# A change to a kernel

A Trainium2 kernel in Tile. Each change is traced through the code before it is run; then its result is given, and at the end why.

## The inputs

From the reference program:

~~~python
D_MODEL = 1024
BATCH = 1
SEQ = 256
DEPTH = 2
CHUNK = 64
Q_BLOCK = 128
D_FF = 2816
NORM_EPS = 1e-6
A_HEADS = 4
A_QK_DIM = 64
A_V_DIM = 2 * A_QK_DIM
A_WIDTH = A_HEADS * A_V_DIM
A_COLS = 3 * A_WIDTH
B_HEAD_DIM = 64
B_WIDTH = D_MODEL - A_WIDTH
B_HEADS = B_WIDTH // B_HEAD_DIM
B_DECAY_RANK = 64
B_A_RANK = 64
B_GATE_RANK = 128
B_VRES_RANK = 32
B_LN_EPS = 64e-5
B_COLS = 3 * B_WIDTH + B_DECAY_RANK + B_A_RANK + B_GATE_RANK
B_SPLITS = [B_WIDTH, 2 * B_WIDTH, 3 * B_WIDTH, 3 * B_WIDTH + B_DECAY_RANK,
            3 * B_WIDTH + B_DECAY_RANK + B_A_RANK]
EVEN_IN = A_COLS + B_COLS
C_HEADS = 4
C_QK_DIM = D_MODEL // C_HEADS
C_V_DIM = 2 * C_QK_DIM
C_QK_WIDTH = C_HEADS * C_QK_DIM
C_V_WIDTH = C_HEADS * C_V_DIM
ODD_IN = 2 * C_QK_WIDTH + 2 * C_V_WIDTH
N_EVEN = (DEPTH + 1) // 2
N_ODD = DEPTH // 2
kernel_name = 'hybrid_diffattn_rwkv7_retention_macaron'
~~~

The reference program's inputs, by name, type and shape:

~~~text
x: float32 [1, 256, 1024]
norms: float32 [2, 6, 1024]
ffn_wgu: float32 [2, 2, 1024, 5632]
ffn_wd: float32 [2, 2, 2816, 1024]
even_w_in: float32 [1, 1024, 3328]
even_w_out: float32 [1, 1024, 1024]
diff_lam: float32 [1, 4, 64]
diff_subln: float32 [1, 128]
rwkv_mu: float32 [1, 1792]
rwkv_vec: float32 [1, 7, 512]
rwkv_w_up: float32 [1, 64, 512]
rwkv_a_up: float32 [1, 64, 512]
rwkv_g_up: float32 [1, 128, 512]
rwkv_v0: float32 [0, 512]
rwkv_v_down: float32 [0, 512, 32]
rwkv_v_up: float32 [0, 32, 512]
odd_w_in: float32 [1, 1024, 6144]
odd_w_out: float32 [1, 2048, 1024]
~~~

## The kernel

This version passes the check below. Parts that the changes do not touch are left out, as marked.

~~~python
import math
from contextlib import ExitStack
import numpy as np
import concourse.bass as bass
import concourse.tile as tile
from concourse import mybir
F32 = mybir.dt.float32
F32R = mybir.dt.float32r
BF16 = mybir.dt.bfloat16
AF = mybir.ActivationFunctionType
ALU = mybir.AluOpType
AX = mybir.AxisListType
PSUM = bass.MemoryType.PSUM
P = 128
# ... lines 15 to 18 left out
EPS = 1e-6
# ... lines 20 to 24 left out
NRAW0, FIRST = 12, 56
CONSTANTS = 40
# ... lines 27 to 42 stand in the diff
    at, n = {}, 0
    for name, w in spec:
        at[name] = (n, n + w)
        n += w
    return at, n
C0, C0_N = _columns([("ident", 128)])
# ... lines 49 to 54 left out
PR, PR_N = _columns(
# ... lines 56 to 86 left out
def _layout(inputs):
    a = {n: np.asarray(v) for n, v in inputs.items()}
    f = np.float32
    def cols(w, k_tiles=4):
        k, n = w.shape
        return w.reshape(-1, k_tiles, P, n).transpose(0, 2, 1, 3).reshape(-1, P, k_tiles * n)
    def ffn(l, j, i):
# ... lines 94 to 98 left out
        dn = cols(a["ffn_wd"][l, j], 2)
        out = []
        for c in range(NCH):
            out += [gu[c, 0], gu[c, 1]]
            if c:
                out.append(dn[c - 1])
        return out + [dn[NCH - 1]]
    def even():
        w, out = a["even_w_in"][0], []
        b0 = 1536
        at = {"k": b0 + 512, "r": b0, "v": b0 + 1024, "q2": 0, "k2": 512, "v2": 1024}
        for c in EVEN_ORDER:
            if c == "low":
                out += list(cols(w[:, b0 + 1536 :], 8))
            elif c in ("q2", "k2"):
# ... lines 114 to 120 stand in the diff
        def ch(c):
            return list(cols(w[:, c : c + 512]))
        def head(c):
            return list(cols(w[:, c : c + 256], 8))
        for h in range(4):
            out += ch(2048 + h * 512) + ch(4096 + h * 512)
            if h:
                out += wo[2 * h - 2 : 2 * h]
# ... lines 129 to 131 left out
        return out + wo[6:8]
    units = []
    for i, (kind, l, j) in enumerate(PLAN):
        units += ffn(l, j, i) if kind == "ffn" else even() if kind == "even" else odd()
# ... lines 136 to 145 left out
    s, _ = PR["mu_s"]
# ... lines 147 to 152 left out
    s, _ = PR["r_k"]
# ... lines 154 to 175 left out
class Trunk:
# ... lines 177 to 185 left out
        self.even_cm = tc.tile_pool(name="even", bufs=1)
        self.even_p = self.even_cm.__enter__()
        self.first_cm = tc.tile_pool(name="first", bufs=NRAW0)
        self.first_p = self.first_cm.__enter__()
        c0 = self.sb.tile([P, P + PR_N], F32, name="c0")
        self.ident, self.par = c0[:, :P], c0[:, P:]
# ... lines 192 to 202 left out
        self.pos = [0, 0]
# ... lines 204 to 210 left out
    def hx(self, b):
        return self.sb.tile([P, 512], F32R, tag=f"hx{b}", name="hx", bufs=2)
    def small(self, n, name, bufs=4):
        return self.sb.tile([P, n], F32, tag=name, name=name, bufs=bufs)
    def ps(self, tag, name="ps"):
        return self.ps_p.tile([P, 512], F32, tag=tag, name=name)
    def tp(self, name="tp"):
        return self.ps("tp", name)
# ... lines 219 to 226 left out
    def pump(self):
        nc = self.nc
        at = min(self.pos)
        lim = min(2 * self.n_units, 2 * at + (NW if at > 5 else 6))
        while self.n_split < lim:
# ... lines 232 to 236 left out
                r = (self.first_p if i < FIRST else self.raw_p).tile([P, 1024], F32, tag="raw", name="raw")
# ... lines 238 to 245 left out
            r = self.raws.pop(i)
            h = self.w_p.tile([P, 1024], F32R, tag="wh", name="wh")
            l = self.w_p.tile([P, 1024], F32R, tag="wl", name="wl")
            n = 512 if i < SPLIT else 1024
            for c in range(0, 1024, n):
                c = slice(c, c + n)
                nc.scalar.copy(out=h[:, c], in_=r[:, c])
# ... lines 253 to 259 stand in the diff
        k0 = 0 if first else 8 - n
        mm = self.nc.tensor.matmul
        for i in range(n):
            h, l = w[2 * i // n]
            c = slice(i % (n // 2) * width, (i % (n // 2) + 1) * width)
            kt = k0 + i
# ... lines 266 to 271 stand in the diff
        mm = self.nc.tensor.matmul
        for n in range(2):
            for t in range(2):
                wh, wl = w[t]
                c = slice(n * 512, n * 512 + 512)
# ... lines 277 to 283 stand in the diff
            o = ps[:, t * 256 : t * 256 + 256]
            for kt in range(8):
                h, l = w[kt // 4]
                c = slice(kt % 4 * 256 + t * P, kt % 4 * 256 + t * P + P)
# ... lines 288 to 293 stand in the diff
        mm = self.nc.tensor.matmul
        for kt in range(8):
            h, l = w[kt // 4]
            c = slice(kt % 4 * 256 + t * P, kt % 4 * 256 + t * P + P)
            both = self.xp[:, kt].rearrange("p a b t -> p (a b t)")
            mm(ps, lhsT=h[:, c], rhs=both, start=kt == 0, stop=False)
            mm(ps[:, :256], lhsT=l[:, c], rhs=both[:, :256], start=False, stop=kt == 7)
        return ps
    def joined(self, u, out):
        for t in range(2):
            ps = self.proj_parts(u, t)
# ... lines 305 to 316 stand in the diff
            nc.vector.tensor_tensor(out=hl, in0=tp[:, :256], in1=hh.bitcast(F32), op=ALU.subtract)
        else:
            nc.scalar.mul(out=hh, in_=tp[:, :256], mul=g)
            nc.vector.scalar_tensor_tensor(
                out=hl, in0=tp[:, :256], scalar=g, in1=hh.bitcast(F32), op0=ALU.mult, op1=ALU.subtract
            )
        return [v.rearrange("p (a t) -> p a t", a=2) for v in (hh, hl)]
    def power(self, v, eps, n=1, name="rs"):
        s = self.small(n, "pw_in")
        r = self.small(n, name, bufs=6)
# ... lines 327 to 343 left out
    def pre_(self, b, gi):
        nc, x = self.nc, self.x[b]
        xh, xl = self.xh[:, :, b], self.xl[:, :, b]
        for q in range(2):
            tp = self.tp()
            for i in range(4):
                kt = q * 4 + i
                nc.tensor.transpose(tp[:, i * P : (i + 1) * P], x[:, kt * P : (kt + 1) * P], self.ident)
            for i in range(4):
                kt = q * 4 + i
# ... lines 354 to 368 left out
        tp = self.tp()[:, :P]
        self.nc.tensor.matmul(tp, lhsT=rw, rhs=self.ident, start=True, stop=True)
        self.nc.scalar.copy(out=self.rsb[:, b], in_=tp)
# ... lines 372 to 377 left out
    def post(self, b, acc, gi, half, rs=None):
        with self.tc.high_priority(LIFT_POST):
            self.post_(b, acc, gi, half, rs)
    def post_(self, b, acc, gi, half, rs):
# ... lines 382 to 394 left out
        rs = self.power2(ss, EPS * s * s, "rsp")
# ... lines 396 to 400 left out
    def ffn(self, b, u, l, j):
# ... lines 402 to 405 left out
        xT, rs = self.pre(b, gi), None
        acc = None
        hT, h = {}, {}
        def turn(c):
            hT[c] = self.turn(b, h.pop(c).rearrange("p (a t) -> p a t", a=2))
        for c in range(NCH + 1):
            if c == 3:
                self.gpost(gi)
            if c < NCH and not c0 <= c < c1:
# ... lines 415 to 417 left out
                if rs is None:
                    rs = self.rstd(b)
# ... lines 420 to 434 left out
            elif c < NCH:
                if b == 0:
                    while 1 not in J:
                        yield "wait"
# ... lines 439 to 463 left out
            if acc is None:
                acc = [self.ps(f"ac{b}") for _ in range(2)]
# ... lines 466 to 478 left out
    def odd(self, b, u, l, j):
        nc, mx, S = self.nc, self.mix, self.shared
        gi = l * 3 + 1
        xT, rs = self.pre(b, gi), None
# ... lines 483 to 489 left out
        acc = None
        ms, hT = {}, {}
        def chunk():
# ... lines 493 to 496 left out
            if rs is None:
                rs = self.rstd(b)
# ... lines 499 to 502 left out
        def value(h, ps):
# ... lines 504 to 524 left out
        def turn(h, i):
            hT[h, i] = self.turn(b, ms[h].rearrange("p (a t) -> p a t", t=P)[:, 2 * i : 2 * i + 2])
        def out(h):
            nonlocal u, acc
            if acc is None:
                acc = [self.ps(f"ac{b}") for _ in range(2)]
# ... lines 531 to 538 left out
        for ps in chunk():
# ... lines 540 to 545 left out
        for ps in chunk():
            yield
        gate(0, ps)
        for c in range(2):
            for n in "qk":
                for h in (2 * c, 2 * c + 1):
                    if b == 0:
                        while "in1" not in S:
                            yield "wait"
# ... lines 555 to 590 left out
    def even(self, b, u, l, j):
        nc, mx, io = self.nc, self.mix, self.io
        gi = l * 3 + 1
        xT, rs = self.pre(b, gi), None
        self.gpost(gi)
        S = self.shared
# ... lines 597 to 609 left out
        def last_cols(parts):
            at = 0
            while at < len(parts):
# ... lines 613 to 616 left out
                at = to
        def shifted(parts, name):
            zm = T2("zm", 516).rearrange("p (a t) -> p a t", a=4)
            if b:
                first = S[f"last_{name}"]
            else:
                last = S[f"last_{name}"] = mx.tile([P, 4], F32, name=f"last_{name}")
                if name == "s":
                    V.memset(last, 0.0)
            n = len(parts)
            if b:
                V.tensor_copy(out=zm[:, :n, 0], in_=first[:, :n])
            else:
                V.memset(zm[:, :n, 0], 0.0)
            for src, mu, omu, dst, i in parts:
                r = src.shape[0]
                nc.scalar.mul(out=zm[:r, i, 1:], in_=src, mul=mu)
                V.scalar_tensor_tensor(
                    out=dst, in0=src, scalar=omu, in1=zm[:r, i, :P], op0=ALU.mult, op1=ALU.add
                )
            if not b:
                for r, c in last_cols(parts):
                    V.tensor_copy(out=last[:r, c], in_=zm[:r, c, P])
# ... lines 640 to 645 stand in the diff
                [
                    (tp[:, i * P : (i + 1) * P], self.col(mu, i), om[:, om_at + i : om_at + i + 1], d[:, i], i)
                    for i in range(4)
# ... lines 649 to 661 stand in the diff
            nc.tensor.transpose(tp[:, 2 * P : 3 * P], z[:, 128:256], self.ident)
            low = T2("low")[:, : 3 * P].rearrange("p (a t) -> p a t", a=3)
            shifted(
                [
                    (tp[:64, 0:P], self.col("mu_s", 0, 64), om[:64, 8:9], low[:64, 0], 0),
                    (tp[:64, P : 2 * P], self.col("mu_s", 1, 64), om[:64, 9:10], low[:64, 1], 1),
                    (tp[:, 2 * P : 3 * P], self.col("mu_s", 2), om[:, 10:11], low[:, 2], 2),
# ... lines 669 to 671 left out
            nc.scalar.activation(out=low[:64, 0], in_=low[:64, 0], func=AF.Tanh)
            V.memset(low[64:65, 0:2], 1.0)
# ... lines 674 to 691 stand in the diff
            self.row(mu, R_MUV, 512)
            nc.gpsimd.dma_start(out=zs[1:], in_=z[: P - 1])
# ... lines 694 to 698 left out
            v = mx.tile([P, 512], F32, tag=f"rv{b}", name="rv")
# ... lines 700 to 703 left out
        def keys(i, ps):
            rsb = self.rsb.rearrange("p b t -> p (b t)")[:, None, :].to_broadcast([P, 2, 256])
            V.tensor_tensor(
                out=kT[:, 2 * i : 2 * i + 2], in0=ps.rearrange("p (a t) -> p a t", a=2), in1=rsb, op=ALU.mult
            )
        def queries(i, ps):
            if i == 0:
                for n in range(2):
                    S[f"qT{n}"] = self.hx(n).bitcast(F32).rearrange("p (a t) -> p a t", a=4)
            p = ps.rearrange("p (a b t) -> p a b t", a=2, b=2)
            for h in (2 * i, 2 * i + 1):
                for n in range(2):
                    nc.scalar.mul(out=S[f"qT{n}"][:, h], in_=p[:, h % 2, n], mul=0.125 * 4.0 ** (h + 1))
        def values(ps):
# ... lines 718 to 788 stand in the diff
            yield
    def even_constants(self):
# ... lines 791 to 796 left out
    def even_setup(self):
        nc, mx, S = self.nc, self.mix, self.shared
        V = nc.vector
        S.update(self.constants)
        om = mx.tile([P, 20], F32, name="om")
        for name, at, n in (("mu_k", 0, 4), ("mu_r", 4, 4), ("mu_s", 8, 3)):
            s = PR[name][0]
            V.tensor_scalar(
                out=om[:, at : at + n], in0=self.par[:, s : s + n], scalar1=-1.0, scalar2=1.0, op0=ALU.mult, op1=ALU.add
# ... lines 806 to 825 left out
        nl = mx.tile([P, 1], F32, name="nl")
# ... lines 827 to 830 left out
    def attention(self, b, qT, kT, rs):
        nc, mx, S = self.nc, self.mix, self.shared
        V, A, mm = nc.vector, nc.scalar, nc.tensor.matmul
        n, H = (b + 1) * P, 4 >> b
        d0 = CE["dist"][0] + 256 - n
        dist = S["ce"][:, None, d0 : d0 + n].to_broadcast([P, H, n])
        nsl = CE["nsl"][0]
        ss = self.small(4, "ss4", 2)
# ... lines 839 to 844 stand in the diff
                    r = slice(m * 64, m * 64 + 64)
                    mm(sp[m][:, i], lhsT=qT[r, h, :], rhs=kT[r, h, :n], start=True, stop=True)
            s = mx.tile([P, 2, H, n], F32, tag="s", name="s")
            for m in range(2):
                V.scalar_tensor_tensor(
                    out=s[:, m], in0=sp[m], scalar=rs[:, 0:1], in1=dist, op0=ALU.mult, op1=ALU.add
                )
            mxv = self.small(8, "mx", 2)[:, : 2 * H].rearrange("p (m h) -> p m h", m=2)
            V.tensor_reduce(out=mxv, in_=s, axis=AX.X, op=ALU.max)
            slopes = S["ce"][:, None, nsl + h0 : nsl + h0 + H].to_broadcast([P, 2, H])
            V.tensor_tensor(out=mxv, in0=mxv, in1=slopes, op=ALU.mult)
            sm = self.small(8, "sm", 2)[:, : 2 * H].rearrange("p (m h) -> p m h", m=2)
            for m in range(2):
                for i, h in enumerate(heads):
                    A.activation(
# ... lines 860 to 862 left out
            ri = self.small(8, "ri", 2)[:, : 2 * H].rearrange("p (m h) -> p m h", m=2)
            V.reciprocal(out=ri, in_=sm)
            V.tensor_tensor(out=ri[:, 1], in0=ri[:, 1], in1=S["nl"].to_broadcast([P, H]), op=ALU.mult)
            for i in range(H):
                A.mul(out=s[:, 1, i], in_=s[:, 1, i], mul=ri[:, 1, i : i + 1])
                V.scalar_tensor_tensor(
# ... lines 869 to 877 stand in the diff
                    c = (i * (b + 1) + k) * P
# ... lines 879 to 884 stand in the diff
                    mm(
                        op[:, i * P : (i + 1) * P], lhsT=pT[:, i, k], rhs=S[f"av{k}"][:, h * P : (h + 1) * P],
                        start=k == 0, stop=k == b,
                    )
# ... lines 889 to 900 stand in the diff
        ce = lambda name: S["ce"][:, CE[name][0] : CE[name][1]]
        om = S["om"]
        ar = mx.tile([P, 4, 2, P], F32, tag=f"ar{b}", name="ar")
        be = mx.tile([P, 4, P], F32, tag=f"be{b}", name="be")
        ka = mx.tile([P, 4, P], F32, tag=f"ka{b}", name="ka")
# ... lines 906 to 913 stand in the diff
                mm(pc[:, i], lhsT=th[:, t * P : (t + 1) * P], rhs=ce("ucum"), start=True, stop=True)
            w = mx.tile([P, 2, 2, P + 1], F32, tag="w", name="w")
            wx, wi = w[:, 0], w[:, 1]
            A.activation(out=wx, in_=pc, func=AF.Exp, scale=-KW)
            A.activation(out=wi, in_=pc, func=AF.Exp, scale=KW)
            kk = self.t2("kk")[:, : 2 * P].rearrange("p (a t) -> p a t", a=2)
            for i in range(2):
                t = 2 * g + i
                A.mul(out=kk[:, i], in_=fk[:, t], mul=self.col("k_k", t))
            V.scalar_tensor_tensor(out=be[:, T], in0=ta[:, T], scalar=1.0, in1=kk, op0=ALU.add, op1=ALU.mult)
            V.tensor_tensor(out=be[:, T], in0=be[:, T], in1=wi[:, :, 1:], op=ALU.mult)
            V.tensor_tensor(out=ar[:, T, 0], in0=kk, in1=wx[:, :, :P], op=ALU.mult)
            for i in range(2):
                t = 2 * g + i
                A.activation(
                    out=ta[:, t], in_=ta[:, t], func=AF.Identity, scale=om[:, 11 + t : 12 + t],
                    bias=om[:, 15 + t : 16 + t],
                )
            V.tensor_tensor(out=ta[:, T], in0=ta[:, T], in1=fk[:, T], op=ALU.mult)
            V.tensor_tensor(out=ka[:, T], in0=ta[:, T], in1=wi[:, :, 1:], op=ALU.mult)
            V.tensor_tensor(out=ar[:, T, 1], in0=fr[:, T], in1=wx[:, :, 1:], op=ALU.mult)
            nc.gpsimd.tensor_tensor(out=fr[:, T], in0=fr[:, T], in1=ta[:, T], op=ALU.mult)
# ... lines 936 to 941 stand in the diff
                mm(pn[:, 0, i], lhsT=kk[:, i], rhs=S["ce"][:, t : t + 2 * WIDE], start=True, stop=True)
                mm(pn[:, 1, i], lhsT=fr[:, 2 * g + i], rhs=self.par[:, s : s + 2 * WIDE], start=True, stop=True)
            n4 = lambda v: v.rearrange("p (i c) -> p i c", i=2)
            n = nd[:, 4 * g : 4 * g + 4]
# ... lines 946 to 951 stand in the diff
        V, G, A, mm = nc.vector, nc.gpsimd, nc.scalar, nc.tensor.matmul
        ce = lambda name: S["ce"][:, CE[name][0] : CE[name][1]]
        ac = lambda name: self.ps(f"ac{1 - b}", name)
        if b == 0:
            work = mx.tile([P, 4, 8, 64], F32, tag="work", name="work")
            nt, xy, XP, nf = (work[:, i] for i in range(4))
        else:
            nt, xy, XP, nf, s0 = (mx.tile([P, 8, 64], F32, tag=t, name="work") for t in ("th", "ta", "fk", "fr", "w"))
        h8 = lambda ap: ap.rearrange("p (h c) -> p h c", c=64)
        h32 = lambda ap: ap.rearrange("p (h c) -> p h c", c=32)
        pair = lambda name, n: [ac(name)[:, : 4 * n].rearrange("p (h c) -> p h c", h=4) for _ in range(2)]
        m32 = lambda name: ce(name)[:, None, :].to_broadcast([P, 8, 32])
        bc = lambda ap: ap[:, :, None].to_broadcast([ap.shape[0], ap.shape[1], 64])
        lo, hi = slice(0, 64), slice(64, 128)
        halves = (lo, hi)
        Q = [slice(32 * q, 32 * q + 32) for q in range(4)]
        vh = lambda h: S[f"v{b}"][:, h * 64 : h * 64 + 64]
        heads = [(h, halves[h % 2], h // 2) for h in range(8)]
        ar, be, ka, ends, nd, bon = F
        xy = xy.rearrange("p h c -> p (h c)")
        xx, yy = h32(xy[:, :256]), h32(xy[:, 256:])
        pp = XP[:, :, :32]
        Y = mx.tile([P, 8, P], F32, name=f"inv{b}")
# ... lines 975 to 977 left out
        G.memset(XP[Q[0], :, 32:], 0.0)
        pl = pair("pl", 64)
        for h, r, i in heads:
            for c in halves:
# ... lines 982 to 988 stand in the diff
                mm(px[Q[q], h], lhsT=nt[Q[q], h, Q[q % 2]], rhs=self.ident[Q[q], Q[q]], start=True, stop=True)
# ... lines 990 to 1009 stand in the diff
                mm(p1[Q[q + 1], h], lhsT=nt[Q[q], h, 32:], rhs=xx[Q[q], h], start=True, stop=True)
# ... lines 1011 to 1016 stand in the diff
                mm(p2[Q[q], h], lhsT=pp[Q[q + 1], h], rhs=yy[Q[q + 1], h], start=True, stop=True)
        for h in range(8):
            mm(po[Q[1], h], lhsT=yy[Q[1], h], rhs=pp[Q[1], h], start=True, stop=True)
        G.tensor_copy(out=XP[Q[1], :, 32:], in_=xx[Q[1]])
        A.copy(out=XP[Q[1], :, :32], in_=po[Q[1]])
        A.copy(out=Y[Q[0], :, Q[1]], in_=p2[Q[0]])
# ... lines 1023 to 1043 stand in the diff
            return t
        p = pair("pm", P)
# ... lines 1046 to 1054 stand in the diff
                yield
            sc = self.small(4, "sc", 2)
# ... lines 1057 to 1062 stand in the diff
            mm(pr[:, h], lhsT=mt[h % 2][:, i], rhs=vh(h), start=True, stop=not b)
# ... lines 1064 to 1092 stand in the diff
            p = pair("pk", P)
            for n, src in enumerate((ka, be)):
# ... lines 1095 to 1100 stand in the diff
                mm(o, lhsT=gt[h % 2][:, i - 2 * g], rhs=vh(h), start=True, stop=False)
                if b:
# ... lines 1103 to 1109 stand in the diff
        G.tensor_tensor(out=bv, in0=h8(S[f"v{b}"]), in1=bc(bon), op=ALU.mult)
        G.tensor_tensor(out=bv, in0=bv, in1=h8(lb), op=ALU.add)
        mean = self.small(8, "mean", 2)
        V.tensor_reduce(out=mean, in_=yc, axis=AX.X, op=ALU.add)
        V.tensor_scalar(out=mean, in0=mean, scalar1=1.0 / 64, scalar2=None, op0=ALU.mult)
        V.tensor_tensor(out=yc, in0=yc, in1=bc(mean), op=ALU.subtract)
        A.activation(out=sq, in_=yc, func=AF.Square, scale=0.125)
# ... lines 1117 to 1119 left out
        V.tensor_tensor(out=yc, in0=yc, in1=bc(r8), op=ALU.mult)
        V.tensor_tensor(out=yc, in0=yc, in1=h8(lw), op=ALU.mult)
        V.tensor_tensor(out=yc, in0=yc, in1=bv, op=ALU.add)
# ... lines 1123 to 1130 stand in the diff
            yield from getattr(self, kind)(b, u, l, j)
            u += SIZES[kind]
# ... lines 1133 to 1151 stand in the diff
            bounds[n] = s[0]
            n += SIZES[s[0]]
        ends = {n: None}
        for at in bounds:
            if at:
                ends[at] = None
# ... lines 1158 to 1165 stand in the diff
            if done[b] or waits[b]:
                return False
            if b == 1:
                return pos[1] < pos[0] or done[0]
            ahead = pos[0] - pos[1]
            if pos[0] in ends and pos[0] not in after_even and ahead:
# ... lines 1172 to 1190 stand in the diff
                    if self.first_p is not None:
                        self.first_cm.__exit__(None, None, None)
                        self.first_p = None
# ... lines 1194 to 1207 stand in the diff
                        self.even_cm.__exit__(None, None, None)
                        self.even_p = None
            except StopIteration:
                done[b] = True
# ... lines 1212 to 1215 left out
def kernel(**inputs):
    import concourse.bacc as _bacc
    from concourse.bass_utils import run_bass_kernel_spmd as _run
    arrays = {f"in_{n}_dram": v for n, v in _layout(inputs).items()}
    nc = _bacc.Bacc("TRN2", target_bir_lowering=False, num_devices=1)
    io = {
        n[3:-5]: nc.dram_tensor(n, v.shape, mybir.dt.from_np(v.dtype), kind="ExternalInput").ap()
        for n, v in arrays.items()
# ... lines 1224 to 1229 left out
~~~

## The check

Each version is built for the chip and then run in the instruction-level simulator with its race detector on. The run must end, and the outputs must be finite and agree with the reference within bounds. A version can fail by a data race, a semaphore race, a deadlock, NaN or inf, wrong values, a read of memory that it has not written, or a refusal by the build. The simulator fills memory that was never written with NaN and refuses most reads of bytes that still belong to an earlier tile. Tile gives a tile its slot at its first write; tiles of one tag take their slots in the order in which the code first writes them, while other ready work may be reordered; a deadlock over slots is found when the kernel is built.

## Change 1, to the kernel above

~~~diff
--- before.py
+++ after.py
@@ -27,16 +27,13 @@
 LAG = 3
 LAG0 = (6, 12)
 WIDE = 16
-LAGS = {"even": (7, 10, 2)}
 LIFT_PRE, LIFT_POST = 300, 100
 X = (0, 1, 2)
 SPLIT = 6
 JOINT = {None: (2, 11), 0: (1, 11)}
-LIFT = (200, 600, 600)
-RATE = (1, 1, 1.15)
-LANES = (2, 1, 0)
+LIFT = 600
 U_FFN, U_EVEN, U_ODD = 3 * NCH, 17, 32
-EVEN_ORDER = ("k", "r", "low", "q2", "k2", "v", "v2")
+EVEN_ORDER = ("k", "r", "low", "v", "q2", "k2", "v2")
 PLAN = [("ffn", 0, 0), ("even", 0, 0), ("ffn", 0, 1), ("ffn", 1, 0), ("odd", 1, 0), ("ffn", 1, 1)]
 SIZES = {"ffn": U_FFN, "even": U_EVEN, "odd": U_ODD}
 def _columns(spec):
@@ -114,7 +111,8 @@
                 out += [cols(w[:, i : i + 256], 8)[0] for i in (at[c], at[c] + 256)]
             else:
                 out += list(cols(w[:, at[c] : at[c] + 512]))
-        return out + list(cols(a["even_w_out"][0], 2))
+        wo = list(cols(a["even_w_out"][0], 2))
+        return out + wo[2:] + wo[:2]
     def odd():
         w, out = a["odd_w_in"][0], []
         wo = list(cols(a["odd_w_out"][0], 2))
@@ -253,7 +251,10 @@
                 nc.vector.tensor_tensor(out=l[:, c], in0=r[:, c], in1=h[:, c].bitcast(F32), op=ALU.subtract)
             self.split.setdefault(i // 2, []).append((h, l))
             self.n_split += 1
-    def proj(self, ps, u, first, last, xT, width=512):
+    def proj(self, *a):
+        for _ in self.proj_slices(*a):
+            pass
+    def proj_slices(self, ps, u, first, last, xT, width=512):
         w = self.split[u]
         xh, xl = xT
         n = 2048 // width
@@ -266,6 +267,8 @@
             mm(ps[:, :width], lhsT=xh[:, kt, :], rhs=h[:, c], start=first and i == 0, stop=False)
             mm(ps[:, :width], lhsT=xh[:, kt, :], rhs=l[:, c], start=False, stop=False)
             mm(ps[:, :width], lhsT=xl[:, kt, :], rhs=h[:, c], start=False, stop=last and i == n - 1)
+            if i == n // 2 - 1:
+                yield "slice", 1.4
     def outp(self, acc, u, hT, first, last):
         w = self.split[u]
         hh, hl = hT
@@ -277,7 +280,7 @@
                 mm(acc[n], lhsT=hh[:, t], rhs=wh[:, c], start=first and t == 0, stop=False)
                 mm(acc[n], lhsT=hh[:, t], rhs=wl[:, c], start=False, stop=False)
                 mm(acc[n], lhsT=hl[:, t], rhs=wh[:, c], start=False, stop=last and t == 1)
-    def proj_features(self, ps, u):
+    def features_slices(self, ps, u):
         w, xh, xl = self.split[u], self.xh, self.xl
         mm = self.nc.tensor.matmul
         for t in range(2):
@@ -288,6 +291,8 @@
                 mm(o, lhsT=h[:, c], rhs=xh[:, kt], start=kt == 0, stop=False)
                 mm(o, lhsT=h[:, c], rhs=xl[:, kt], start=False, stop=False)
                 mm(o, lhsT=l[:, c], rhs=xh[:, kt], start=False, stop=kt == 7)
+                if kt == 3 or (kt == 7 and not t):
+                    yield "slice", 1.4
     def proj_parts(self, u, t):
         ps = self.ps("mm")
         w = self.split[u]
@@ -305,12 +310,12 @@
             o = out[:, t * 256 : t * 256 + 256]
             self.nc.scalar.copy(out=o, in_=ps[:, 256:])
             self.nc.vector.tensor_tensor(out=o, in0=ps[:, :256], in1=o, op=ALU.add)
-    def turn(self, b, src, g=None):
+    def turn(self, b, src, g=None, into=None):
         nc = self.nc
         tp = self.tp()
         for t in range(2):
             nc.tensor.transpose(tp[:, t * P : (t + 1) * P], src[:, t], self.ident)
-        t = self.hx(b)
+        t = self.hx(b) if into is None else into
         hh, hl = t[:, :256], t[:, 256:]
         if g is None:
             nc.scalar.copy(out=hh, in_=tp[:, :256])
@@ -640,6 +645,8 @@
         om = S["om"]
         def feature(ps, name, mu, om_at):
             z = scaled(ps, T2("z"))
+            yield 0, 1.3
+            yield from self.room(2.6)
             tp = transposes(z, 4)
             d = mx.tile([P, 4, P], F32, tag=f"f{name}", name=f"f{name}")
             shifted(
@@ -649,13 +656,16 @@
                 ],
                 name,
             )
-            return d
+            done[name] = d
+            yield 0.45, 0
         ups = S["ups"]
         kT = S["akT"]
         done = {}
         def low_rank(ps):
             z = T2("z")
             scaled(ps[:, :256], z[:, :256])
+            yield 0, 1.1
+            yield from self.room(2.2)
             tp = self.tp()
             nc.tensor.transpose(tp[:64, 0:P], z[:, 0:64], self.ident)
             nc.tensor.transpose(tp[:64, P : 2 * P], z[:, 64:128], self.ident)
@@ -674,18 +684,26 @@
             sxg = mx.tile([P, P], F32, tag=f"sxg{b}", name="sxg")
             nc.scalar.activation(out=sxg, in_=low[:, 2], func=AF.Tanh, scale=0.5)
             V.tensor_scalar(out=sxg, in0=sxg, scalar1=0.5, scalar2=0.5, op0=ALU.mult, op1=ALU.add)
+            yield 0.35, 3.2
+            yield from self.room(1.5)
             pw = self.tp("pw")
             mm(pw, lhsT=low[:65, 0], rhs=ups[:65, 0], start=True, stop=True)
             th = mx.tile([P, 512], F32, tag="th", name="th")
             nc.scalar.activation(out=th, in_=pw, func=AF.Tanh, scale=0.5)
             V.tensor_scalar(out=th, in0=th, scalar1=1.0, scalar2=None, op0=ALU.add)
+            yield 0.9, 0
+            yield from self.room(1.5)
             pa = self.tp("pa")
             for t in range(4):
                 mm(pa[:, t * P : (t + 1) * P], lhsT=ups[:65, 1, t * P : (t + 1) * P], rhs=low[:65, 1], start=True, stop=True)
             ta = mx.tile([P, 4, P], F32, tag="ta", name="ta")
             nc.scalar.activation(out=ta.rearrange("p a b -> p (a b)"), in_=pa, func=AF.Tanh, scale=0.5)
-            F = self.rwkv_features(b, done["k"], done["r"], th, ta)
-            S[f"core{b}"] = self.spawn(2 * b, self.rwkv(b, F, sxg))
+            yield 0.9, 0
+            while "k" not in done or "r" not in done:
+                yield
+            yield 0, 1.8
+            F = yield from self.rwkv_features(b, done["k"], done["r"], th, ta)
+            yield from self.rwkv(b, F, sxg)
         def value(ps):
             z = scaled(ps, T2("z"))
             zs, mu = T2("zs"), T2("mu")
@@ -718,71 +736,61 @@
             av = mx.tile([P, 512], F32, tag=f"av{b}", name="av")
             scaled(ps, av)
             S[f"av{b}"] = av
-        steps = {
+        jobs = {
             "k": lambda ps: feature(ps, "k", "mu_k", 0),
             "r": lambda ps: feature(ps, "r", "mu_r", 4),
-            "low": low_rank, "v": value, "v2": values,
+            "low": low_rank,
         }
-        left = None
         for c in EVEN_ORDER:
             if c in ("q2", "k2"):
                 for i in range(2):
                     if b == 0:
-                        while "in1" not in S:
-                            yield "wait"
                         ps = self.ps("mm")
-                        self.proj_features(ps, u)
+                        yield from self.features_slices(ps, u)
                         (queries if c == "q2" else keys)(i, ps)
+                        self.stream_took = 1.4
+                    else:
+                        self.stream_took = 0
                     u += 1
-                    if left:
-                        left()
-                        left = None
-                    if i:
-                        done[c] = True
-                        if "k2" in done and "q2" in done:
-                            done["att"] = self.spawn(1, self.attention(b, S[f"qT{b}"], kT, rs))
+                    if i and c == "k2":
+                        att = self.spawn(1 + 3 * b, self.attention(b, S[f"qT{b}"], kT, rs), 1.5)
                     yield
                 continue
             ps = self.ps("mm")
             if c != "low":
-                self.proj(ps, u, True, False, xT)
+                yield from self.proj_slices(ps, u, True, False, xT)
+                self.stream_took = 1.4
                 u += 1
-                if left:
-                    left()
                 if rs is None:
                     rs = self.rstd(b)
                 yield
-                self.proj(ps, u, False, True, xT)
-                if f"in{b}" not in S:
+                yield from self.proj_slices(ps, u, False, True, xT)
+                if c == EVEN_ORDER[0]:
                     self.spread(b, rs)
-                    S[f"in{b}"] = True
             else:
-                self.proj(ps, u, True, True, xT, 256)
-                if left:
-                    left()
+                yield from self.proj_slices(ps, u, True, True, xT, 256)
+            self.stream_took = 1.4
             u += 1
-            def left(c=c, ps=ps):
-                done[c] = steps[c](ps)
-            if c == "low" or c == EVEN_ORDER[-1]:
-                left()
-                left = None
+            if c in jobs:
+                job = self.spawn(2 * b, jobs[c](ps))
+                if c == "low":
+                    core = S[f"core{b}"] = job
+            else:
+                with self.tc.high_priority(LIFT):
+                    (value if c == "v" else values)(ps)
             if c == EVEN_ORDER[-1]:
                 S[f"through{b}"] = True
             yield
-        att, core = done["att"], S[f"core{b}"]
         def free():
             return S["core0"]["done"] if b else "through1" in S
         acc = None
-        for i, job in enumerate((att, att, core, core)):
-            while not job["done"] or (acc is None and not free()):
+        for i, job in enumerate((core, core, att, att)):
+            while not job["done"] or self.now < job["at"] or (acc is None and not free()):
                 yield "wait"
-            if i == 2:
-                mr = S[f"mr{b}"]
-                rest = [self.turn(b, mr[:, 2 * k : 2 * k + 2]) for k in range(2)]
-            hT = S.pop(f"att{b}{i}") if i < 2 else rest[i - 2]
             if acc is None:
                 acc = [self.ps(("mm", "ac1")[b]) for _ in range(2)]
-            self.outp(acc, u, hT, i == 0, i == 3)
+            self.outp(acc, u, S.pop(f"{'att' if i > 1 else 'mr'}{b}{i % 2}"), i == 0, i == 3)
+            self.stream_took = 2.8
             u += 1
             if i == 3:
                 self.post(b, acc, gi, False)
@@ -839,6 +847,7 @@
         ma = self.hx(b).bitcast(F32).rearrange("p (a t) -> p a t", a=4)
         for h0 in range(0, 4, H):
             heads = range(h0, h0 + H)
+            yield from self.room(4.5, 2)
             sp = [self.tp("sp").rearrange("p (h k) -> p h k", h=H) for _ in range(2)]
             for i, h in enumerate(heads):
                 for m in range(2):
@@ -869,9 +878,10 @@
                     out=s[:, 0, i], in0=s[:, 0, i], scalar=ri[:, 0, i : i + 1], in1=s[:, 1, i],
                     op0=ALU.mult, op1=ALU.add,
                 )
-            yield
+            yield 1.7, 8.0
             while f"av{b}" not in S:
                 yield
+            yield from self.room(1.6)
             tp = self.tp()
             for i in range(H):
                 for k in range(b + 1):
@@ -879,6 +889,8 @@
                     nc.tensor.transpose(tp[:, c : c + P], s[:, 0, i, k * P : (k + 1) * P], self.ident)
             pT = mx.tile([P, H, b + 1, P], F32, tag="pT", name="pT")
             A.copy(out=pT.rearrange("p h k t -> p (h k t)"), in_=tp)
+            yield 0.45, 1.3
+            yield from self.room(3.0)
             op = self.tp("op")[:, : H * P]
             for i, h in enumerate(heads):
                 for k in range(b + 1):
@@ -889,12 +901,15 @@
             A.copy(out=ma[:, h0 : h0 + H].rearrange("p h c -> p (h c)"), in_=op)
             for i, h in enumerate(heads):
                 self.sumsq(op[:, i * P : (i + 1) * P], P ** -0.5, ss[:, h : h + 1])
-            yield
+            yield 0.9, 0
         r4 = self.power(ss, EPS, 4, "r4")
         V.tensor_tensor(out=ma, in0=ma, in1=r4[:, :, None].to_broadcast([P, 4, P]), op=ALU.mult)
-        yield
+        yield 0, 5.0
         for i in range(2):
+            yield from self.room(1.6)
             S[f"att{b}{i}"] = self.turn(b, ma[:, 2 * i : 2 * i + 2], S["sub"])
+            yield 0.25, 0
+        yield 0, 1.6
     def rwkv_features(self, b, fk, fr, th, ta):
         nc, mx, S = self.nc, self.mix, self.shared
         V, mm, A = nc.vector, nc.tensor.matmul, nc.scalar
@@ -906,8 +921,10 @@
         ends = mx.tile([P, 2, 4], F32, tag=f"ends{b}", name="ends")
         nd = mx.tile([P, 8], F32, tag=f"nd{b}", name="nd")
         bon = mx.tile([P, 8], F32, tag=f"bon{b}", name="bon")
+        kks = []
         for g in range(2):
             T = slice(2 * g, 2 * g + 2)
+            yield from self.room(1.6)
             pc = self.tp("pc")[:, : 2 * (P + 1)].rearrange("p (a t) -> p a t", a=2)
             for i in range(2):
                 t = 2 * g + i
@@ -936,6 +953,11 @@
             V.tensor_copy(out=ends[:, 0, T], in_=wi[:, :, 0])
             V.tensor_copy(out=ends[:, 1, T], in_=wx[:, :, P])
             A.activation(out=kk, in_=kk, func=AF.Square)
+            kks.append(kk)
+            yield 0.45, 0.3
+        yield 0, 4.5
+        for g, kk in enumerate(kks):
+            yield from self.room(1.2)
             pn = self.tp("pn")[:, : 8 * WIDE].rearrange("p (n i c) -> p n i c", n=2, i=2)
             for i in range(2):
                 t, s = CE["ind"][0], PR["r_k"][0] + 2 * (2 * g + i)
@@ -946,6 +968,7 @@
             V.tensor_scalar(out=n4(n), in0=pn[:, 0, :, :2], scalar1=1e-24, scalar2=-2.0, op0=ALU.max, op1=ALU.mult)
             V.reciprocal(out=n, in_=n)
             V.tensor_copy(out=n4(bon[:, 4 * g : 4 * g + 4]), in_=pn[:, 1, :, :2])
+            yield 0.9, 0
         return ar, be, ka, ends, nd, bon
     def rwkv(self, b, F, sxg):
         nc, mx, S = self.nc, self.mix, self.shared
@@ -982,7 +1005,7 @@
                 mm(pl[h % 2][c, i], lhsT=be[r, i, c], rhs=ar[r, i, 0, c], start=True, stop=True)
         for q in range(2):
             V.tensor_tensor(out=nt[:, q::2], in0=pl[q], in1=bc(nd[:, q::2]), op=ALU.mult)
-        yield
+        yield 0.8, 1.6
         px = h32(ac("px")[:, :256])
         for h in range(8):
             for q in range(4):
@@ -990,20 +1013,21 @@
         V.tensor_tensor(out=xx, in0=px, in1=m32("m1"), op=ALU.mult)
         V.tensor_tensor(out=xx, in0=xx, in1=m32("eye"), op=ALU.add)
         V.transpose(out=yy, in_=xx)
-        yield
+        yield 0.7, 1.9
         for b2 in (2, 4, 8, 16):
             p1 = h32(ac("p1")[:, :256])
             for h in range(8):
                 for q in range(4):
                     mm(p1[Q[q], h], lhsT=nt[Q[q], h, Q[q % 2]], rhs=xx[Q[q], h], start=True, stop=True)
             V.tensor_tensor(out=pp, in0=p1, in1=m32(f"m{b2}"), op=ALU.mult)
+            yield 0.66, 0.9
             p2 = h32(ac("p2")[:, :256])
             for h in range(8):
                 for q in range(4):
                     mm(p2[Q[q], h], lhsT=pp[Q[q], h], rhs=yy[Q[q], h], start=True, stop=True)
             V.tensor_tensor(out=yy, in0=p2, in1=yy, op=ALU.add)
             V.transpose(out=xx, in_=yy)
-            yield
+            yield 0.66, 1.5
         p1 = h32(ac("p1")[:, :256])
         for h in range(8):
             for q in (0, 2):
@@ -1011,6 +1035,7 @@
         A.copy(out=pp[Q[1]], in_=p1[Q[1]])
         V.tensor_copy(out=pp[Q[3]], in_=p1[Q[3]])
         G.tensor_copy(out=XP[Q[0], :, :32], in_=xx[Q[0]])
+        yield 0.3, 0.9
         p2, po = h32(ac("p2")[:, :256]), h32(ac("p2")[:, :256])
         for h in range(8):
             for q in (0, 2):
@@ -1023,21 +1048,23 @@
         V.tensor_copy(out=Y[Q[2], :, Q[3]], in_=p2[Q[2]])
         for q in (2, 3, 0, 1):
             G.tensor_copy(out=Y[Q[q], :, Q[q]], in_=yy[Q[q]])
+        yield 0.6, 0.3
         po = pair("po", 64)
         for h, r, i in heads:
             mm(po[h % 2][lo, i], lhsT=be[r, i, lo], rhs=ar[r, i, 0, hi], start=True, stop=True)
         for q in range(2):
             V.tensor_tensor(out=nf[lo, q::2], in0=po[q][lo], in1=bc(nd[lo, q::2]), op=ALU.mult)
-        yield
+        yield 0.8, 1.6
         p1 = h8(ac("p1"))
         for h in range(8):
             mm(p1[hi, h], lhsT=nf[lo, h], rhs=XP[lo, h], start=True, stop=True)
         A.copy(out=XP[hi], in_=p1[hi])
+        yield 0.9, 1.2
         p2 = h8(ac("p2"))
         for h in range(8):
             mm(p2[lo, h], lhsT=XP[hi, h], rhs=Y[hi, h, hi], start=True, stop=True)
         V.tensor_copy(out=Y[lo, :, hi], in_=p2[lo])
-        yield
+        yield 0.9, 0
         def masked(p, mask):
             t = mx.tile([P, 4, P], F32, tag=f"gram{b}", name="gram", bufs=2)
             V.tensor_tensor(out=t, in0=p, in1=mask[:, None, :].to_broadcast([P, 4, P]), op=ALU.mult)
@@ -1046,9 +1073,20 @@
         for h, r, i in heads:
             mm(p[h % 2][:, i], lhsT=ka[r, i], rhs=ar[r, i, 0], start=True, stop=True)
         mt = [masked(q, ce("mk")[:, :P]) for q in p]
-        yield
+        yield 1.7, 0 if b else 1.0
+        if not b:
+            bt = []
+            for src, t in ((be, nf), (ka, XP)):
+                pt = ac("pt")
+                for i in range(4):
+                    nc.tensor.transpose(pt[:, i * P : i * P + P], src[:, i], self.ident)
+                t = t.rearrange("p h c -> p (h c)")
+                A.copy(out=t, in_=pt)
+                bt.append(t.rearrange("p (a c) -> p a c", a=4))
+            yield 0.9, 0.5
         while f"v{b}" not in S:
             yield
+        yield 0, 1.0
         if b:
             G.memset(s0, 0.0)
             while "st" not in S:
@@ -1057,6 +1095,7 @@
             V.tensor_tensor(out=sc, in0=S["ends0"][:, 1], in1=ends[:, 0], op=ALU.mult)
             for q, r in enumerate(halves):
                 V.tensor_tensor(out=s0[r, q::2], in0=S["st"][r], in1=bc(sc[r]), op=ALU.mult)
+            yield 0, 1.8
         R, Z = nt, xy.rearrange("p (h c) -> p h c", c=64)
         pr = h8(ac("pr"))
         for h, _, i in heads:
@@ -1064,29 +1103,21 @@
             if b:
                 mm(pr[:, h], lhsT=ar[:, i, 0], rhs=s0[:, h], start=False, stop=True)
         A.copy(out=R, in_=pr)
-        yield
+        yield 1.8 * (b + 1), 1.3
         pz = h8(ac("pz"))
         for h, _, _ in heads:
             mm(pz[:, h], lhsT=Y[:, h], rhs=R[:, h], start=True, stop=True)
         V.tensor_tensor(out=Z, in0=pz, in1=bc(nd), op=ALU.mult)
-        yield
+        yield 1.8, 1.4
         if not b:
             st = mx.tile([P, 4, 64], F32, tag="st", name="st")
-            bt = []
-            for src in (be, ka):
-                pt = ac("pt")
-                for i in range(4):
-                    nc.tensor.transpose(pt[:, i * P : i * P + P], src[:, i], self.ident)
-                t = mx.tile([P, 4, P], F32, tag=f"gram{b}", name="bt", bufs=2)
-                A.copy(out=t.rearrange("p a b -> p (a b)"), in_=pt)
-                bt.append(t)
             pst = h8(ac("pst")[:, :256])
             for h, r, i in heads:
                 mm(pst[r, i], lhsT=bt[0][:, i, r], rhs=Z[:, h], start=True, stop=False)
                 mm(pst[r, i], lhsT=bt[1][:, i, r], rhs=vh(h), start=False, stop=True)
             A.copy(out=st, in_=pst)
             S["st"], S["ends0"] = st, ends
-            yield
+            yield 1.9, 0
         yc, bv, sq = nt, XP, nf
         groups = (slice(0, 4), slice(4, 8))
         for g, T in enumerate(groups):
@@ -1095,6 +1126,7 @@
                 for h, r, i in heads[T]:
                     mm(p[h % 2][:, 2 * n + i - 2 * g], lhsT=src[r, i], rhs=ar[r, i, 1], start=True, stop=True)
             gt = [masked(q, ce("mk")[:, 1:]) for q in p]
+            yield 1.8, 1.9
             py = h8(ac("py")[:, :256])
             for h, _, i in heads[T]:
                 o = py[:, h - 4 * g]
@@ -1103,7 +1135,7 @@
                     mm(o, lhsT=ar[:, i, 1], rhs=s0[:, h], start=False, stop=False)
                 mm(o, lhsT=gt[h % 2][:, 2 + i - 2 * g], rhs=Z[:, h], start=False, stop=True)
             A.copy(out=yc[:, T], in_=py)
-            yield
+            yield 1.8 + 0.9 * b, 0
         lw, lb = self.t2("lnw"), self.t2("lnb")
         self.row(lw, R_LNW, 512)
         self.row(lb, R_LNB, 512)
@@ -1123,8 +1155,14 @@
         pg = ac("pg")
         mm(pg, lhsT=sxg, rhs=S["ups"][:, 2], start=True, stop=True)
         V.tensor_tensor(out=yc, in0=h8(pg), in1=yc, op=ALU.mult)
-        S[f"mr{b}"] = yc.rearrange("p (a h) c -> p a (h c)", a=4)
-        yield
+        mr = yc.rearrange("p (a h) c -> p a (h c)", a=4)
+        yield 0.9, 8.5
+        for i in range(2):
+            yield from self.room(1.6)
+            t = mx.tile([P, 512], F32R, tag=f"gram{b}", name="mr", bufs=2)
+            S[f"mr{b}{i}"] = self.turn(b, mr[:, 2 * i : 2 * i + 2], None, t)
+            yield 0.25, 0
+        yield 0, 1.6
     def block(self, b):
         u = 0
         for kind, l, j in self.plan:
@@ -1133,19 +1171,31 @@
         for q, e in enumerate((self.nc.sync, self.nc.scalar)):
             c = slice(q * 512, q * 512 + 512)
             e.dma_start(out=self.out[b * P : (b + 1) * P, c], in_=self.x[b][:, c])
-    def spawn(self, lane, gen):
-        job = {"gen": gen, "done": False}
-        self.lanes[lane].append(job)
+    def spawn(self, rank, gen, lag=0.0):
+        job = {"gen": gen, "rank": rank, "at": self.now + self.stream_took + lag, "done": False}
+        self.jobs.append(job)
         return job
-    def step_lanes(self):
-        for i in LANES:
-            lane = self.lanes[i]
-            self.credit[i] = min(self.credit[i] + RATE[i], 4.0) if lane else 0.0
-            while lane and self.credit[i] >= 1:
-                self.credit[i] -= 1
-                with self.tc.high_priority(LIFT[i]):
-                    if next(lane[0]["gen"], "end") == "end":
-                        lane.pop(0)["done"] = True
+    def room(self, hold, n=1):
+        while sorted(self.tp_free)[n - 1] > self.now:
+            yield
+        for _ in range(n):
+            self.tp_free = [self.tp_free[1], self.now + hold]
+    def step_jobs(self):
+        for job in sorted(self.jobs, key=lambda j: j["rank"]):
+            if job["at"] > self.now:
+                continue
+            with self.tc.high_priority(LIFT):
+                said = next(job["gen"], "end")
+            if said is None:
+                continue
+            if said == "end":
+                job["done"] = True
+                self.jobs.remove(job)
+            else:
+                self.now += said[0]
+                job["at"] = self.now + said[1]
+            return True
+        return False
     def run(self):
         bounds, n = {}, 0
         for s in self.plan:
@@ -1158,8 +1208,7 @@
         starts = list(bounds)
         n_u = n
         gens, done, pos = [self.block(0), self.block(1)], [False, False], self.pos
-        self.lanes = [[], [], []]
-        self.credit = [0.0] * 3
+        self.jobs, self.now, self.tp_free, self.stream_took, order_cm = [], 0.0, [0.0, 0.0], 0.0, None
         waits = [False, False]
         after_even = {at + SIZES["even"] for at, kind in bounds.items() if kind == "even"}
         def ready(b):
@@ -1172,19 +1221,27 @@
                 return False
             lag = LAG
             for at, kind in bounds.items():
-                if kind in LAGS and LAGS[kind][0] <= pos[0] - at < LAGS[kind][1]:
-                    lag = LAGS[kind][2]
-                elif at == 0 and kind == "ffn" and pos[0] < LAG0[1]:
+                if at == 0 and kind == "ffn" and pos[0] < LAG0[1]:
                     lag = 1 + pos[0] // LAG0[0]
             return ahead < lag
+        sizes = {"low": 1, "out": 2}
+        turns, at = [], next(at for at, kind in bounds.items() if kind == "even")
+        for c in EVEN_ORDER + ("out", "out"):
+            n = sizes.get(c, 2)
+            turns += [0, 1] * 2 if c in ("q2", "k2") else [0] * n + [1] * n
         while not all(done):
             self.pump()
-            order = (0, 1) if ready(0) else (1,) if ready(1) else ()
-            if not order:
-                waits = [False, False]
+            even = at <= pos[1] < at + SIZES["even"] and pos[0] >= at and (pos[0] > at or order_cm is not None)
+            if even and self.step_jobs():
+                continue
+            if even:
+                b = turns[pos[0] + pos[1] - 2 * at]
+            else:
                 order = (0, 1) if ready(0) else (1,) if ready(1) else ()
-                self.step_lanes()
-            b = order[0]
+                if not order:
+                    waits = [False, False]
+                    order = (0, 1) if ready(0) else (1,) if ready(1) else ()
+                b = order[0]
             if pos[b] in bounds:
                 kind = bounds[pos[b]]
                 if kind != "ffn" and self.mix is None:
@@ -1194,14 +1251,27 @@
                     self.mix_cm = self.tc.tile_pool(name=f"mix_{kind}", bufs=1)
                     self.mix = self.mix_cm.__enter__()
                     self.shared = {}
+                    if kind == "even":
+                        order_cm = self.tc.manual_schedule(engines={mybir.EngineType.PE})
+                        order_cm.__enter__()
             try:
-                if next(gens[b]) == "wait":
-                    waits[b] = True
+                said = next(gens[b])
+                if said == "wait":
+                    if even:
+                        self.now = max(self.now + 0.1, min((j["at"] for j in self.jobs), default=0.0))
+                    else:
+                        waits[b] = True
                     continue
+                if said is not None:
+                    self.now += said[1]
+                    continue
+                self.now += self.stream_took
                 pos[b] += 1
                 waits = [False, False]
-                self.step_lanes()
                 if self.mix is not None and b == 1 and bounds.get(pos[1], "ffn") == "ffn" and pos[1] in ends:
+                    if order_cm is not None:
+                        order_cm.__exit__(None, None, None)
+                        order_cm = None
                     self.mix_cm.__exit__(None, None, None)
                     self.mix = None
                     if self.even_p is not None:
~~~

### Trace

1. Hunks, in order.
 - Constants: `LAGS`, `RATE`, `LANES` go. `LIFT` becomes a number. `EVEN_ORDER` puts `v` before `q2`.
 - `_layout`: `even_w_out` units are reordered (`wo[2:] + wo[:2]`).
 - `proj`, `proj_features`: become generators that yield slices. They write `mm` PSUM tiles.
 - `turn`: gains `into`.
 - `feature`, `low_rank`: become jobs with yields. They touch the tiles `z` and `zm`, the tags `fk`, `fr`, `th`, `ta` and PSUM `tp`.
 - `even`: the `left` delay goes, the `in1` wait goes, and `core` is output before `att`.
 - `attention`, `rwkv_features`, `rwkv`: extra yields. `bt` moves from the `gram` tag into `nf`/`XP`. `mr` turns into `gram{b}` tiles.
 - `spawn`, `room`, `step_jobs`, `run`: a simulated clock, a fixed `turns` list, and a manual schedule for PE during the even layer.

2. Weight order. `out + wo[2:] + wo[:2]` is met by `for i, job in enumerate((core, core, att, att))`, with `S.pop` of `mr{b}0`, `mr{b}1`, `att{b}0`, `att{b}1`. Previously units 0,1 were `att` and 2,3 were the rest. The two swaps agree.

3. Does `turns` cover the units? k 4, r 4, low 2, v 4, q2 4, k2 4, v2 4, out 8 make 34 = 2 × 17, with 17 zeros and 17 ones. The index `pos[0] + pos[1] - 2 * at` runs 0..33, so it stays inside.

4. q2 of block 0 needs block 1's `xh` and `xl`, and k2 its `rsb`. Turn order puts both k units of block 1, and thus `self.spread(b, rs)`, before the first q2. Covered.

5. `bt` in `nf` and `XP`. `nf` is last read by the `p1[hi, h]` matmuls, and `XP` by the `p2[lo, h]` matmuls; both are emitted before the transposes. They become `sq` and `bv` only after `pst`. The contents are safe.

6. `gram{b}` has 2 slots. `mt` takes two and is read by `pr`. The two `gt` pairs are each read by `py`. The two `mr` tiles come last and are held to `outp`. Nothing of that tag is first written after them, so they fit.

7. PSUM. `sp` needs two `tp` tiles at once, and `acc` needs two of `mm` or of `ac1`. The Trainium skill gives 8 banks per partition, so four tags of two fill PSUM. `tp_free` also has two entries. So `tp` has two slots.

8. Who frees the `fk` slot? `feature` writes `d = mx.tile([P, 4, P], F32, tag=f"f{name}", name=f"f{name}")`. The tag carries no `b`, and the pool is `tile_pool(name=f"mix_{kind}", bufs=1)`. So block 0 and block 1 share one slot for `fk` and one for `fr`. Block 1's tile may be first written only after block 0's last reader: for `fk` `V.tensor_tensor(out=ta[:, T], in0=ta[:, T], in1=fk[:, T], ...)` at g = 1, for `fr` the `pn` matmul at g = 1. Both are in `rwkv_features(0)`, which runs inside the `low` job of block 0 after `pw` and `pa`.

9. Emission order before the change. With `LAG = 3`, block 0 goes ahead: positions (3,0), (3,1), (4,1), (4,2), (5,2). The step 4→5 is `low` of block 0, and `left()` there traced all of `rwkv_features(0)`. Block 1's `feature` for k ran in its `left()` at its third unit, after that. The lag kept the shared tag legal.

10. Emission order after the change, by the clock from 0.
 - k0 takes four slices to 5.6. Its job is due at 5.6, scales `z`, and resumes at 6.9.
 - One slice of k1 brings 7.0. `room(2.6)` passes, the transposes and `shifted` are traced, and `fk` goes to block 0. Clock 7.45.
 - k1 ends at 7.45 + 4.2 = 11.65. Its job scales, then is due at 12.95.
 - One slice of r0 brings 13.05. `tp_free` is [0, 9.6], so `room` passes and k1's transposes go into a `tp` tile. `shifted` then writes block 1's `fk`.
 - r0 follows and uses the other `tp` slot, then r1. r1's job is due 1.3 after its `scaled`. The first slice of `low` (1.4) passes that, so r1's transposes are traced before low0's job exists.

11. What is held? Block 1's k: `V.scalar_tensor_tensor(out=dst, in0=src, ...)` reads `tp` and writes `fk`, so it waits for the `fk` slot, and `tp` stays occupied. Block 1's r does the same with `fr`, holding the second `tp` slot. Next in tag order is low0's `tp = self.tp()`, which has no free slot. Its transposes come before `pw`, `pa`, `pc` and the readers that release `fk` and `fr`. The cycle is closed: `fk`(1) waits for `rwkv_features(0)`, which waits for low0's `tp`, which waits for `tp` of k1 or r1, which waits for `fk`(1) or `fr`(1).

12. Could reordering save it? `tp` tiles get slots in code order, so low0's cannot pass r1's. The manual PE order forbids it as well. Could block 1's `stt` go earlier? `fk`(0) has readers still to run, so its slot is not released. Could `room` delay k1 or r1 until low0 is through? It looks only at `tp_free` times, knows nothing of `fk`, and its holds are 2.6. The depth of `zm` and `z` is in left-out lines; a single slot there would only stop the schedule sooner.

13. Remaining places. `kks` keeps both `kk` tiles to the `pn` loop. `pn` of g = 0 does not need the second. Waits on `v{b}`, `av{b}` and `st` are each met by a later turn or by core0.

14. Weighing: the shared one-slot `fk`/`fr` tags, now claimed by block 1 before block 0's readers, jam both `tp` slots on every schedule. The finding falls at the build, before any value is computed. The forecast is a deadlock over slots.

Verdict before the run: it deadlocks (chance of passing: 6 in 100).

### Result

The version deadlocked.

~~~text
DeadlockException: Deadlock detected!
Tile fk_2065 (needed by I-2069, InstTensorScalarPtr from kernel.py::639) is waiting for a slot of tag 'fk' (without tag= or offset=, a tile's tag is its name) of pool 'mix_even' (bufs=1); all of that tag's slots are held by fk_1982.
Tile fr_2183 (needed by I-2187, InstTensorScalarPtr from kernel.py::639) is waiting for a slot of tag 'fr' (without tag= or offset=, a tile's tag is its name) of pool 'mix_even' (bufs=1); all of that tag's slots are held by fr_2108.
Tile tp_2221 (needed by I-2222, InstMatmult from kernel.py::670) is waiting for a slot of tag 'tp' (without tag= or offset=, a tile's tag is its name) of pool 'ps' (bufs=2); all of that tag's slots are held by tp_2060, tp_2178.
Tile wh_2263 (needed by I-2265, InstTensorCopy from kernel.py::250) is waiting for a slot of tag 'wh' (without tag= or offset=, a tile's tag is its name) of pool 'wsp' (bufs=8); all of that tag's slots are held by wh_2018, wh_2041, wh_2047, wh_2129, wh_2135, wh_2153, wh_2159, wh_2257.
Tile raw_2457 (needed by I-2458, InstDMACopy from kernel.py::237) is waiting for a slot of tag 'raw' (without tag= or offset=, a tile's tag is its name) of pool 'raw' (bufs=3); all of that tag's slots are held by raw_2157, raw_2255, raw_2261.
If the tiles on a line above must be live at the same time, raise bufs= for their tag or give some of them another tag.
  line 1296, in kernel: with tile.TileContext(nc) as tc:
~~~

## Trying a fix

Steps 8 to 11 hold: fk_2065 and fr_2183 wait for fk_1982 and fr_2108, and tp_2060 and tp_2178 bar tp_2221. Block 1 needs other storage: the later `inv1`. The same slip threatens `th`, `ta`, `s` and `pT`, where block 1 must wait for block 0's readers.

~~~diff
--- before.py
+++ after.py
@@ -649,5 +649,11 @@
             yield from self.room(2.6)
             tp = transposes(z, 4)
-            d = mx.tile([P, 4, P], F32, tag=f"f{name}", name=f"f{name}")
+            if b:
+                if "f1" not in S:
+                    S["f1"] = mx.tile([P, 8, P], F32, name="inv1")
+                f0 = 4 if name == "r" else 0
+                d = S["f1"][:, f0 : f0 + 4]
+            else:
+                d = mx.tile([P, 4, P], F32, tag=f"f{name}", name=f"f{name}")
             shifted(
                 [
@@ -686,4 +692,6 @@
             V.tensor_scalar(out=sxg, in0=sxg, scalar1=0.5, scalar2=0.5, op0=ALU.mult, op1=ALU.add)
             yield 0.35, 3.2
+            while b and "features0" not in S:
+                yield
             yield from self.room(1.5)
             pw = self.tp("pw")
@@ -704,4 +712,5 @@
             yield 0, 1.8
             F = yield from self.rwkv_features(b, done["k"], done["r"], th, ta)
+            S[f"features{b}"] = True
             yield from self.rwkv(b, F, sxg)
         def value(ps):
@@ -848,4 +857,6 @@
         for h0 in range(0, 4, H):
             heads = range(h0, h0 + H)
+            while b and "heads0" not in S:
+                yield
             yield from self.room(4.5, 2)
             sp = [self.tp("sp").rearrange("p (h k) -> p h k", h=H) for _ in range(2)]
@@ -903,4 +914,5 @@
                 self.sumsq(op[:, i * P : (i + 1) * P], P ** -0.5, ss[:, h : h + 1])
             yield 0.9, 0
+        S[f"heads{b}"] = True
         r4 = self.power(ss, EPS, 4, "r4")
         V.tensor_tensor(out=ma, in0=ma, in1=r4[:, :, None].to_broadcast([P, 4, P]), op=ALU.mult)
~~~

Block 1's features fill the 4 KiB of `inv1`, whose `Y` comes only after their readers, so no space is added. By the clock `pw` and `pa` of block 1 would precede block 0's `pc`, and its `sp` block 0's transposes of `s`; two flags prevent both. Waiting jobs hold no PSUM tile, and block 0 never depends on them. Depths in left-out lines and a fault beyond the even layer remain the risk; a pass is more likely than not. Chance of passing: 68 in 100.

The patched version passed the check.

The run confirms that `inv1` for block 1's features, with the two waits, closes the fault; no hunk ran alone, nor on a chip. `heads0` places all of block 1's attention after the head loop of block 0 and may add more order than needed: neither its need nor that forecast of `sp` is shown. "block 0 never depends on them" is false: in `turns`, its last two output units follow block 1's first two, which await its core job.

## Why change 1 failed

The deciding rule, which the message states, is that a tile waits until a slot of its tag is free. A tag without `b` in the one-slot pool of the even layer therefore needs the earlier block's last reader to be able to run first. Before the change `rwkv_features` ran inside `low_rank`, and the lag let block 0's `low` be traced before block 1's features.

On a chip. The build stops while the instructions are being ordered, so no program exists and nothing reaches a chip.

The trace in hindsight. The forecast of a deadlock was right, and steps 8 to 11 decided it. Step 9 stands too: the first `proj` of r is a block's third unit and `left()` for k runs in it, which for block 1 comes after block 0's step from 4 to 5.

Step 1 is inexact on `proj`: it stays an ordinary call that drains the new generator `proj_slices`. Step 12's doubt about the depth of `zm` and `z`, which rested on left-out lines, is settled: the stop came at `fk`, `fr` and `tp`.

Step 13 passes over `th` and `ta`, whose tags also lack the block index. By a recount of the clock, block 1's `pw` and `pa` would be traced before block 0's `pc`. The message named no such fault, and the patched version holds them back with `features0`. The step also passes over `s` and `pT`, which the blocks share as well; no run shows whether they would have stopped the build.

That the weight order of the output units agrees and that `turns` has 34 entries stands by recount.

To carry over. When a change lets one block's jobs be traced before another block's, check every tag without the block index in a one-slot pool: the earlier tile's last use must be traced before the later first write, or at least must not depend, through data, a slot, a fixed engine order or otherwise, on that write or on work that waits for it. Here it depended on PSUM slots held by the write's inputs.
